# A change to a kernel

A Trainium2 kernel in raw Bass. Each change is traced through the code before it is run; then its result is given, and at the end why.

## The inputs

From the reference program:

~~~python
D_MODEL = 1024
BATCH = 1
SEQ = 1024
DEPTH = 1
DEC_BATCH = 8
DEC_SEQ = 4
PAST_LEN = 256
PAGE_SIZE = 128
HEAD_DIM = 64
W_FOX = D_MODEL // 4
W_NSA = D_MODEL // 4
W_HG = D_MODEL // 2
H_FOX = W_FOX // HEAD_DIM
H_NSA = W_NSA // HEAD_DIM
DK_HG = 128
DV_HG = 128
H_HG = W_HG // DV_HG
N_NSA_BRANCH_KV = 6
P_IN = 3 * W_FOX + H_FOX + W_NSA + N_NSA_BRANCH_KV * HEAD_DIM + 3 * H_NSA + 2 * H_HG * DK_HG + 2 * W_HG
Q_BLOCK = 128
FOX_FGATE_BIAS = 4.0
CMP_LEN = 32
CMP_STRIDE = 16
CMP_HIDDEN = 128
SLC_LEN = 64
SLC_TOPN = 16
N_LOCAL_FORCED = 2
WINDOW = 512
N_BUCKETS = 32
MAX_DIST = 128
HG_CHUNK = 64
N_EXPERTS = 16
N_GROUPS = 4
E_PER_GROUP = N_EXPERTS // N_GROUPS
TOPK = 2
D_EXPERT = 256
ALPHA = (2 * DEPTH) ** 0.25
BETA = (8 * DEPTH) ** -0.25
EPS = 1e-5
NEG = -1e30
BIG = 1e30
TINY = 1e-30
F32 = jnp.float32
kernel_name = 'hybrid_fox_nsa_hgrn2_grouped_moe_step'
~~~

The reference program's inputs, by name, type and shape:

~~~text
x_prompt: float32 [1, 1024, 1024]
x_sample: float32 [8, 4, 1024]
cache_fox_kv: float32 [1, 20, 128, 2, 4, 64]
cache_fox_logf: float32 [1, 20, 128, 4]
cache_nsa_kv: float32 [1, 20, 128, 4, 64]
state_nsa_win: float32 [1, 8, 256, 2, 64]
state_hgrn: float32 [1, 8, 4, 128, 128]
page_table: int32 [8, 2]
ln_in_g: float32 [1024]
ln_in_b: float32 [1024]
w_in: float32 [1, 1024, 3472]
b_in: float32 [1, 3472]
hg_lb_logits: float32 [1, 512]
hg_norm_g: float32 [1, 128]
nsa_cmp_w1: float32 [1, 2, 32, 64, 128]
nsa_cmp_w2: float32 [1, 2, 128, 64]
nsa_cmp_pe: float32 [1, 2, 32, 64]
rel_bias_table: float32 [32, 4]
w_out: float32 [1, 1024, 1024]
ln1_g: float32 [1, 1024]
ln1_b: float32 [1, 1024]
router_w: float32 [1024, 16]
router_bias: float32 [16]
exp_w1: float32 [1, 16, 1024, 256]
exp_w3: float32 [1, 16, 1024, 256]
exp_w2: float32 [1, 16, 256, 1024]
ln2_g: float32 [1, 1024]
ln2_b: float32 [1, 1024]
~~~

## The kernel

This version passes the check below. Parts that the changes do not touch are left out, as marked.

~~~python
import math
from contextlib import ExitStack
import numpy as np
import concourse.bass as bass
from concourse import mybir
F32 = mybir.dt.float32
I32 = mybir.dt.int32
ALU = mybir.AluOpType
ACT = mybir.ActivationFunctionType
AXX = mybir.AxisListType.X
P = 128
D = 1024
NC = D // P
SEQ = 1024
DB, DS = 8, 4
NS = DB * DS
NTOK = SEQ + NS
NT = 9
# ... lines 19 to 23 left out
HR = 64
HALVES = NE + (2 * NTOK - NE) // HR
SEG = HALVES // 4
TILES = HALVES // 2
SLOTS = HALVES * HR
NLIM = -(-NTOK // HR)
assert HALVES == 4 * SEG
ALPHA = 2 ** 0.25
EPS = 1e-5
# ... lines 33 to 41 left out
SLCW, WINW = 1151, 767
STRIPW = SLCW + WINW
HALF_GELU = NCMP + DB * NCMPS
# ... lines 45 to 50 stand in the diff
    return P if t < 8 else NS
def bucket(n):
    return n if n < 16 else min(31, 16 + int(np.float32(math.log(n / 16)) / math.log(8) * 16 + 1e-6))
CONST = {}
def shape_constants():
    parts, at = [], 0
    def put(name, a):
        nonlocal at
        full = np.zeros((P, a.shape[1]), np.float32)
# ... lines 60 to 71 left out
    q_of, bk = i // 32, i % 32
# ... lines 73 to 94 left out
    put("iota", np.tile(np.arange(P) * 1.0, (P, 1)))
    tokens = np.arange(NT)[None, :] * P + i[:, None]
    put("token_id", np.tile(np.where(tokens < NTOK, tokens, 0), (1, 2)))
# ... lines 98 to 118 left out
        self.nc, self.ctx, self.known = nc, ctx, known
        self.sems, self.count, self.at = {}, {}, {}
# ... lines 121 to 131 left out
class Engine:
    def __init__(self, ev, e, name):
        self.ev, self.e, self.name, self.jobs = ev, e, name, {}
    def stage(self, name):
        self.key = f"{name}_by_{self.name}"
    def at(self, event):
        key, n = self.ev.known[event] if self.ev.known else ("counting", 1)
        return self.ev.sem(key), n
    def own(self):
        return self.ev.sem(self.last), self.ev.count[self.last]
    def done(self, *events):
        self.last = self.key
        return self.ev.add(self.key, 1, events)
    def moved(self, key, event=None):
        return self.ev.add(key, 16, [event or key])
    def free(self, ring):
        n, depth = self.jobs.get(ring, -1) + 1, len(self.banks[ring])
        return self.at(("drained", ring, n - depth) if n >= depth else "ident_in")
    def emptied(self, ring):
        return self.at(("drained", ring, self.jobs[ring]))
    def bank(self, ring):
        n = self.jobs[ring] = self.jobs.get(ring, -1) + 1
        return self.banks[ring][n % len(self.banks[ring])]
    def filled(self, ring, *events):
        return self.done(("filled", ring, self.jobs[ring]), *events)
    def full(self, ring):
        return self.at(("filled", ring, self.jobs.get(ring, -1) + 1))
    def job(self, ring):
        return self.bank(ring)
    def drained(self, ring, *events):
        return self.done(("drained", ring, self.jobs[ring]), *events)
# ... lines 163 to 166 left out
def program(nc, ctx, I, O_, known):
    ev = Events(nc, ctx, known)
    arena = ctx.enter_context(nc.sbuf_tensor("arena", [P, 53200], F32))
    banks = {r: [ctx.enter_context(nc.psum_tensor(f"{r}{n}", [P, 512], F32))[:, :] for n in range(4)] for r in ("vec", "act")}
# ... lines 171 to 174 left out
    class Zone:
        def __init__(self, at):
            self.at = at
        def take(self, n, *shape, dt=F32):
            a = arena[:, self.at:self.at + n]
            self.at += n
            assert self.at <= 53200, self.at
            if dt is not F32:
                a = a.bitcast(dt)
            if len(shape) == 1:
                a = a.rearrange("p (a b) -> p a b", a=shape[0])
            if len(shape) == 2:
                a = a.rearrange("p (a b c) -> p a b c", a=shape[0], b=shape[1])
            return a
    def skew(base, offset, *dims):
        return bass.AP(base.tensor, base.offset + offset, [list(base.ap[0])] + [list(d) for d in dims])
    z = Zone(0)
    consts = z.take(CW)
# ... lines 193 to 199 stand in the diff
    fkv8, nkvg8 = z.take(512), z.take(400)
    GI = z.take(8 * 16, 8)
    pt_sb, tabX = z.take(16, dt=I32), z.take(H)
# ... lines 203 to 205 left out
    z = Zone(top)
# ... lines 207 to 260 left out
    X = z.take(NT * D, NT)
# ... lines 262 to 267 left out
    Ss = [zs.take(SK) for _ in range(4)]
    PTs = [zs.take(3 * (P + 16), 3) for _ in range(4)]
    fox_sums, sparse_sums = zs.take(512), zs.take(P)
    sg, sm, ss, gsel = zs.take(12), zs.take(8), zs.take(8), zs.take(4)
    assert zs.at <= attention_end, (zs.at, attention_end)
    x1T = z.take(NC * NTOK, NC)
# ... lines 274 to 280 stand in the diff
    rs, csum = zr.take(NT * NE, NT), zr.take(10 * NE, 10)
    KK = zk.take(DB * PAST, DB, NP)
    rb, rm, r1, r2, slot = (zr.take(NT * NE, NT) for _ in range(5))
# ... lines 284 to 287 left out
    c12, s12 = zr.take(2 * NT, 2), zr.take(2 * NT, 2)
    s_int, ek_int, change_int = zr.take(2 * NT, 2, dt=I32), zr.take(HALVES, dt=I32), zr.take(HALVES, dt=I32)
    row_of, tile_of, row_token = zr.take(2 * NT), zr.take(2 * NT), zr.take(TILES, dt=I32)
    row_int, tile_int = zr.take(2 * NT, dt=I32), zr.take(2 * NT, dt=I32)
    zi, zx = Zone(z.at), Zone(z.at)
    in_row, in_tile = zi.take(2 * NT * HR, 2 * NT), zi.take(2 * NT * HALVES, 2 * NT)
    rcmp = zi.take(HALVES * NE, HALVES)
# ... lines 295 to 301 stand in the diff
    ysb = [zy.take(D, 2) for _ in range(2)]
    w_blocks = [[(0, HQ + h * P, P), (P, HF + h * P, P), (2 * P, HG + h * P, P), (3 * P, HI + h * P, P)] for h in range(H)]
    w_blocks.append([x for h in range(H) for x in ((h * P, FQ + h * HD, HD), (h * P + HD, NQ + h * HD, HD))])
    w_blocks.append([(0, FK, 512)])
    w_blocks.append([(0, NKV, 396), (396, FF, 4)])
# ... lines 307 to 312 left out
    PAIRS = [(h, i, kinds) for h in range(H) for i in range(8) for kinds in (("fox", "slc"), ("win", "cmp"))]
    def unit_keys(kind, i):
        if kind == "cmp":
            return 0, min(8 * i + 7, NCMP), 1
        first = max(0, i - 4) if kind == "win" else 0
# ... lines 318 to 326 left out
    def bias_pieces(h, i, kind, a, n):
        first, L, _ = unit_keys(kind, i)
# ... lines 329 to 334 left out
        if kind == "win":
            blocks = local_blocks(i)[a > 0]
            return [(0, n, skew(strip_w[h % 2], WIN - P * i + blocks[0] * P, [2 * P, len(blocks)], [1, P]))]
# ... lines 338 to 340 left out
    def score_tiles(d):
        return Sw[d // 2 % 2] if d % 2 else S[d // 2 % 2]
    def turned_tiles(d):
# ... lines 344 to 349 stand in the diff
    x1_rows = nc.dram_tensor("x1_rows", (NTOK, D), F32, kind="Internal").ap()
    y_rows = nc.dram_tensor("y_rows", (SLOTS, D), F32, kind="Internal").ap()
    block = ctx.enter_context(nc.Block())
    def bcast(src, n):
        return bass.AP(src.tensor, src.offset, [[0, P], [1, n]])
    def after(k, n):
        return not isinstance(k, int) or k >= n
# ... lines 357 to 366 left out
    def _(e):
        E = Engine(ev, e, "sync")
        xp, xs = I["x_prompt"][0], I["x_sample"].rearrange("b t d -> (b t) d")
        for t in range(NT):
            e.dma_start(X1[:rows(t), t, :], xp[t * P:(t + 1) * P] if t < 8 else xs).then_inc(*E.moved(f"x{t}_in"))
            if t == 2:
                e.dma_start(ident, I["consts"][:, 0:P]).then_inc(*E.moved("ident_in"))
# ... lines 374 to 379 left out
        def load_w(k):
# ... lines 381 to 383 left out
            for a, c, n in ([w_blocks[0][x] for x in (1, 0, 2, 3)] if k == 0 else w_blocks[k]):
                e.dma_start(dst[:, :, a:a + n], w_view[:, :, c:c + n]).then_inc(*(E.moved(f"w{k % 2}_in", ("w_in", k)) if k else E.moved(f"first{a // P}_in", ("w_in", 0, a // P))))
        load_w(0)
        e.dma_start(consts[:, P:], I["consts"][:, P:]).then_inc(*E.moved("consts_in"))
        e.dma_start(ln_g, bcast(I["ln_in_g"], D)).then_inc(*E.moved("ln_in"))
        e.dma_start(ln_b, bcast(I["ln_in_b"], D)).then_inc(*E.moved("ln_in"))
# ... lines 390 to 399 left out
        e.wait_ge(*E.at("strip rows"))
        e.dma_start(strip_row, strip_tmp[0:H, :]).then_inc(*E.moved("strips_out", "strips stored"))
        load_w(1)
        e.wait_ge(*E.at("x_spill"))
        e.wait_ge(*E.at("strips stored"))
        for h in range(H):
            e.dma_start(strip_rows[h], bcast(strip_row[h], STRIPW)).then_inc(*E.moved("strips_spread", "strips spread"))
# ... lines 407 to 450 left out
        def load_wo(half, chunks):
            cols, name = slice(half * 512, half * 512 + 512), f"wo{half}_in"
            if chunks.start < 4:
                e.dma_start(Wo[half][0:64, chunks, :], wo_rows[0][:, chunks, cols]).then_inc(*E.moved(name))
                e.dma_start(Wo[half][64:128, chunks, :], wo_rows[1][:, chunks, cols]).then_inc(*E.moved(name))
            else:
                e.dma_start(Wo[half][:, chunks, :], wo_rows[2][:, chunks.start - 4:chunks.stop - 4, cols]).then_inc(*E.moved(name))
# ... lines 458 to 461 left out
        e.dma_start(ln_g, bcast(I["ln1_g"][0], D)).then_inc(*E.moved("ln1_in"))
        e.dma_start(ln_b, bcast(I["ln1_b"][0], D)).then_inc(*E.moved("ln1_in"))
# ... lines 464 to 474 left out
        def load_residual(t):
            e.dma_start(X[:rows(t), t, :], x_spill[:rows(t), t * D:(t + 1) * D]).then_inc(*E.moved(f"xres{t}_in"))
        load_residual(0)
        load_residual(1)
        for n in range(DB * NP):
            e.dma_start(skew(FoxK[:, n // NP, n % NP, :], 0, [DB * NP * 256, 2], [1, 256]), kvp[page_of(n)].rearrange("a p k x -> p (a k) x")).then_inc(*E.moved("fox_cache_in"))
# ... lines 481 to 490 left out
        e.wait_ge(*E.at("x1 normalised"))
        e.dma_start(ln_g, bcast(I["ln2_g"][0], D)).then_inc(*E.moved("ln2_in"))
        e.dma_start(ln_b, bcast(I["ln2_b"][0], D)).then_inc(*E.moved("ln2_in"))
        e.wait_ge(*E.at("experts known"))
# ... lines 495 to 502 left out
        e.wait_ge(*E.at("changes known"))
        def next_gate_up(j, p):
            first, second = ((stream, expert_at(stream, j), fresh_at(stream, j)) for stream in (p, 2 + p))
# ... lines 506 to 508 left out
        def next_down(j, p):
            first, second = ((stream, expert_at(stream, j), fresh_at(stream, j)) for stream in (p, 2 + p))
            e.wait_ge(msem["dn_filled"], 4 * j + 2 * p - 2)
            for stream, expert, fresh in (first, second):
# ... lines 513 to 516 left out
        with e.Fori(2, SEG) as j:
            next_gate_up(j, 0)
            next_down(j - 1, 1)
# ... lines 520 to 529 stand in the diff
        E = Engine(ev, e, "tensor")
        E.banks = banks
        mm = e.matmul
        E.stage("p1")
# ... lines 534 to 586 left out
        for n, piece in enumerate(pieces_of(0)):
            if n < 3:
                e.wait_ge(*E.at(("xT ready", n)))
# ... lines 590 to 744 left out
        def scores(d):
            h, i, kinds = PAIRS[d]
            for j, a, n in score_chunks(i, kinds):
                kind = kinds[j]
                first, L, nb = unit_keys(kind, i)
# ... lines 750 to 760 left out
        def transposes(d):
            h, i, kinds = PAIRS[d]
            e.wait_ge(*E.at(("probs", d)))
            for j, kind in enumerate(kinds):
                _, L, nb = unit_keys(kind, i)
# ... lines 766 to 772 left out
        def values(d):
# ... lines 774 to 784 left out
            else:
                bk = E.banks["summed"][0]
                first, L, nb = unit_keys("win", i)
# ... lines 788 to 1027 left out
        bk = E.bank("vec")
        n = NT * NE
        mm(bk[:, 0:n], C["before"], rm.rearrange("p t n -> p (t n)"), start=True, stop=False)
        mm(bk[:, 0:n], ones, csum[:, 0:NT, :].rearrange("p t n -> p (t n)"), start=False, stop=True)
        mm(bk[:, n:n + NE], ones, csum[:, NT, :], start=True, stop=True).then_inc(*E.filled("vec"))
        e.wait_ge(*E.free("vec"))
        bk = E.bank("vec")
        for x in range(2 * NT):
            e.wait_ge(*E.at(("rows placed", x // NT)))
# ... lines 1037 to 1042 stand in the diff
                e.wait_ge(msem["xt_by_act"], k)
                e.wait_ge(msem["xt_by_vec"], k)
            for half in range(2):
                for c in range(4):
                    last = e.transpose(xt_bank[half][:, c * P:(c + 1) * P], xg[buffer][:, 4 * half + c, :], ident)
                last.then_inc(msem["xt_filled"], 1)
        def turn_hidden(k, b):
# ... lines 1050 to 1052 left out
            e.transpose(ht_bank[:, P:2 * P], hid[b][:, P:2 * P], ident).then_inc(msem["ht_filled"], 1)
# ... lines 1054 to 1065 left out
        def down(k, j, p):
# ... lines 1067 to 1069 left out
            for half, done in enumerate(("y_left", "y_right")):
                e.wait_ge(msem[done], k + 1)
                for f in range(2):
                    for g in range(2):
                        o, slot = slice(HR * g, HR * g + HR), (2 * g + p + 1) % 4
                        last = mm(dn_bank[half][o], hT[p][:, f, o], Wd[:, slot, f, half * 512:(half + 1) * 512], start=f == 0, stop=f == 1)
                last.then_inc(msem["dn_filled"], 1)
# ... lines 1077 to 1082 stand in the diff
            gate_up(2 * i + 1, i, 1)
            down(2 * i, i, 0)
            turn_rows(2 * i + 3, 1, 1 if odd else 3)
            turn_hidden(2 * i + 1, 1)
            gate_up(2 * i + 2, i + 1, 0)
            down(2 * i + 1, i, 1)
        two_tiles(0, False)
        with e.Fori(0, SEG // 2 - 1) as i:
            two_tiles(2 * i + 1, True)
            two_tiles(2 * i + 2, False)
        turn_hidden(TILES - 2, 0)
        gate_up(TILES - 1, SEG - 1, 1)
# ... lines 1095 to 1113 stand in the diff
        E.banks = banks
        act = e.activation
        def roots(g):
            r = rstd[:, GROUPS[g][0]:GROUPS[g][-1] + 1]
            e.wait_ge(*E.at(("variances", "ln0", g)))
            act(r, r, ACT.Sqrt).then_inc(*E.done(("rstd", "ln0", g)))
        def turned(g, rings=("vec", "act")):
            a, n = GROUPS[g][0] * P, sum(rows(t) for t in GROUPS[g])
            for c in range(NC):
                ring = "act" if c % 2 else "vec"
                if ring in rings:
                    e.wait_ge(*E.full(ring))
                    bk = E.job(ring)
                    act(xT[:, c, a:a + n], bk[:, 0:n], ACT.Identity, bias=lncol[:, 1, c:c + 1], scale=lncol[:, 0, c:c + 1]).then_inc(*E.drained(ring, ("xT ready", g)))
# ... lines 1128 to 1134 left out
        e.wait_ge(*E.at(("eps", 0)))
        act(rstd[:, 0:1], eps_col, ACT.Sqrt).then_inc(*E.done("root table"))
        for a in range(0, STRIPW, 512):
# ... lines 1138 to 1140 left out
            act(strip_tmp[0:H, a:a + n], bk[0:H, 0:n], ACT.Identity, scale=-1.0).then_inc(*E.drained("act", "strip rows"))
# ... lines 1142 to 1150 left out
        def projected(k, m, third):
# ... lines 1152 to 1154 left out
            if k < H:
                dst = (HQs, HZ, HY)[m][k % 2]
                act(dst[:, a:a + n], bk[:, 0:n], ACT.Identity, bias=bcol[:, 4 * m + k:4 * m + k + 1]).then_inc(*E.drained("act", ("projected", k, m)))
# ... lines 1158 to 1163 left out
            last.then_inc(*E.drained("act", "QT ready"))
        def softplus(h):
# ... lines 1166 to 1168 left out
            act(ke, ke, ACT.Exp, scale=-1.0).then_inc(*E.done())
            e.wait_ge(*E.own())
            act(ke, ke, ACT.Ln, bias=1.0).then_inc(*E.done(("softplus", h)))
# ... lines 1172 to 1246 left out
        act(LF, LF, ACT.Exp, scale=-1.0).then_inc(*E.done())
        e.wait_ge(*E.own())
        act(LF, LF, ACT.Ln, bias=1.0).then_inc(*E.done("fox softplus"))
# ... lines 1250 to 1266 left out
        def sums(d):
            h, i, _ = PAIRS[d]
# ... lines 1269 to 1271 left out
        for it in range(n + 3):
# ... lines 1273 to 1278 left out
            if 0 <= d < n:
                h, i, kinds = PAIRS[d]
                for j, kind in enumerate(kinds):
                    _, L, nb = unit_keys(kind, i)
# ... lines 1283 to 1292 left out
            if it < n:
                h, i, kinds = PAIRS[it]
                for j, kind in enumerate(kinds):
                    _, L, _ = unit_keys(kind, i)
# ... lines 1297 to 1300 left out
        def rstd_of(tag, t):
            r = rstd[:rows(t), t:t + 1]
            e.wait_ge(*E.at(("variance", tag, t)))
            act(r, r, ACT.Ln).then_inc(*E.done())
            e.wait_ge(*E.own())
            act(r, r, ACT.Exp, scale=-0.5).then_inc(*E.done(("rstd", tag, t)))
# ... lines 1307 to 1316 left out
        def sample_exps():
            for k in range(4):
                e.wait_ge(*E.at(("sample scores", k)))
                x = Ss[k][:, 0:(SK if k < 3 else NCMPS)]
                act(x, x, ACT.Exp, bias=sm[:, k:k + 1], accum_out=ss[:, k:k + 1]).then_inc(*E.done(("sample exp", k)))
        def sample_probs_turned():
            for k in range(4):
                e.wait_ge(*E.full("act"))
                bk = E.job("act")
                if k < 3:
                    e.copy(PTs[k][:, 0:2, 0:P], bk[:, 0:2 * P].rearrange("p (c n) -> p c n", c=2)).then_inc(*E.done())
                    e.copy(PTs[k][:NS, 2, 0:P], bk[:NS, 2 * P:3 * P]).then_inc(*E.drained("act"))
# ... lines 1329 to 1375 left out
        def gate_exp(k, b):
# ... lines 1377 to 1379 left out
            act(eb[b], gu_bank[b][:, 0:FE], ACT.Exp, scale=-1.0).then_inc(msem["exp_done"], 1)
        def hidden_turned(k, b):
            e.wait_ge(msem["ht_filled"], k + 1)
            e.copy(hT[b], ht_bank[:, 0:2 * P].rearrange("p (c n) -> p c n", c=2)).then_inc(msem["ht_done"], 1)
        e.wait_ge(*E.at("row tokens"))
# ... lines 1385 to 1404 stand in the diff
        E.banks = banks
        tt, ts, stt, cp = e.tensor_tensor, e.tensor_scalar, e.scalar_tensor_tensor, e.tensor_copy
        def transposed(dst, tag, tiles=range(NT)):
            for t in tiles:
                r = rows(t)
                e.wait_ge(*E.full("vec"))
                bk = E.job("vec")
# ... lines 1412 to 1417 stand in the diff
                r = rows(t)
                e.wait_ge(*E.at(f"x{t}_in"))
                for half in range(2):
                    e.bn_stats(stats[:r, t, 6 * half:6 * half + 6], X1[:r, t, 512 * half:512 * half + 512]).then_inc(*E.done())
            e.wait_ge(*E.own())
            for t in tiles:
                r = rows(t)
                e.bn_aggr(mv[:r, t, :], stats[:r, t, :]).then_inc(*E.done())
# ... lines 1426 to 1429 left out
            ts(r, mv[:, tiles[0]:tiles[-1] + 1, 1], EPS, None, ALU.add).then_inc(*E.done(("variances", "ln0", g)))
            e.wait_ge(*E.at(("rstd", "ln0", g)))
            e.reciprocal(r, r).then_inc(*E.done())
            e.wait_ge(*E.own())
            for t in tiles:
                x, r = X1[:rows(t), t, :], rows(t)
                ts(x, x, mv[:r, t, 0:1], rstd[:r, t:t + 1], ALU.subtract, ALU.mult).then_inc(*E.done(("x normal", t)))
        e.wait_ge(*E.at("ln_in"))
        def gain_and_shift(g):
            e.wait_ge(*E.at(("x transposed pe", g)))
            for t in GROUPS[g]:
                x, r = X1[:rows(t), t, :], rows(t)
                tt(x, x, ln_g[:r], ALU.mult).then_inc(*E.done())
                e.wait_ge(*E.own())
                tt(x, x, ln_b[:r], ALU.add).then_inc(*E.done(("x scaled", t)))
# ... lines 1445 to 1449 left out
        for c in range(0, NC, 2):
            e.wait_ge(*E.full("vec"))
            bk = E.job("vec")
            ts(xT[:, c, a:a + n], bk[:, 0:n], lncol[:, 0, c:c + 1], lncol[:, 1, c:c + 1], ALU.mult, ALU.add).then_inc(*E.drained("vec", "xT by vec"))
# ... lines 1454 to 1460 left out
        e.memset(skew(reset, 0, [P, 8]), 0.0).then_inc(*E.done())
        e.memset(skew(reset, SEQ, [DS, DB]), 0.0).then_inc(*E.done())
        e.wait_ge(*E.at("attn_in"))
        ts(bcolq[:, 1, :], bcolq[:, 0, :], -HD ** -0.5, None, ALU.mult).then_inc(*E.done())
        e.wait_ge(*E.own())
        ts(bcolq[:, 0, :], bcolq[:, 0, :], HD ** -0.5, None, ALU.mult).then_inc(*E.done("bcolq ready"))
# ... lines 1467 to 1469 left out
        for h in range(H):
# ... lines 1471 to 1475 left out
            stt(lev[0], hz, 0.0, ke, ALU.min, ALU.subtract).then_inc(*E.done())
            e.wait_ge(*E.own())
            tt(hk, lev[0], hz, ALU.subtract).then_inc(*E.done(("g-z", h)))
# ... lines 1479 to 1710 left out
        def add_halves(d):
            h, i, _ = PAIRS[d]
# ... lines 1713 to 1721 left out
        for it in range(n + 3):
# ... lines 1723 to 1775 left out
        def sample_scores():
            e.wait_ge(*E.own())
            for k in range(4):
                w = SK if k < 3 else NCMPS
                bias = f_bias if k == 0 else s_bias[:, 0:SK] if k < 3 else s_bias[:, SK:SKC]
# ... lines 1781 to 1843 left out
        def step(ins, *ev_):
            ins.then_inc(*E.done(*ev_))
            e.wait_ge(*E.own())
# ... lines 1847 to 1853 left out
        def route(tiles):
# ... lines 1855 to 1871 left out
            limit = gm_.rearrange("p t g -> p (t g)").unsqueeze(2).to_broadcast([P, 4 * n, 4])
# ... lines 1873 to 1923 left out
        bk = E.job("vec")
# ... lines 1925 to 1937 left out
        tt(slot, bk[:, 0:NT * NE].rearrange("p (t n) -> p t n", n=NE), cnt.unsqueeze(1).to_broadcast(b3), ALU.add).then_inc(*E.drained("vec"))
# ... lines 1939 to 1943 left out
        i18 = s_int.rearrange("p n t -> p (n t)")
        step(cp(i18, s18))
        for dst, whole, op, by in ((tile_of, tile_int, ALU.logical_shift_right, 6), (row_of, row_int, ALU.bitwise_and, HR - 1)):
            step(ts(whole, i18, by, None, op))
            step(cp(dst, whole))
        for n in range(2):
            x = slice(n * NT, (n + 1) * NT)
            for dst, width, at in ((in_tile, HALVES, tile_of), (in_row, HR, row_of)):
                w = [P, NT, width]
                step(tt(dst[:, x], C["iota"][:, 0:width].unsqueeze(1).to_broadcast(w), at[:, x].unsqueeze(2).to_broadcast(w), ALU.is_equal))
                if dst is in_tile:
                    step(tt(dst[:, x], dst[:, x], C["token_id"][:, x].unsqueeze(2).to_broadcast(w), ALU.mult))
            E.ev.at[("rows placed", n)] = (E.key, E.ev.count[E.key])
        step(tt(change[:, 1:], ek[:, 1:], ek[:, 0:HALVES - 1], ALU.not_equal))
        step(cp(change_int[:, 1:], change[:, 1:]), "changes known")
        e.wait_ge(*E.full("vec"))
        bk = E.job("vec")
# ... lines 1961 to 1966 stand in the diff
        step(tt(rt1, c12[:, 0, :], c12[:, 1, :], ALU.add))
        step(ts(rt1, rt1, TINY, None, ALU.max))
        step(e.reciprocal(rt1, rt1))
        step(stt(c12, c12, 1 / ALPHA, rt1.unsqueeze(1).to_broadcast([P, 2, NT]), ALU.mult, ALU.mult), "weights known")
        def rows_turned(k, b):
# ... lines 1972 to 1974 left out
            cp(xgT[b][:, 4:8, :], xt_bank[1].rearrange("p (c n) -> p c n", c=4)).then_inc(msem["xt_by_vec"], 1)
        def silu(k, b):
            g, u = gu_bank[b][:, 0:FE], gu_bank[b][:, FE:]
            e.wait_ge(msem["exp_done"], k + 1)
            ts(eb[b], eb[b], 1.0, None, ALU.add).then_inc(msem["silu_steps"], 1)
            e.wait_ge(msem["silu_steps"], 3 * k + 1)
            e.reciprocal(eb[b], eb[b]).then_inc(msem["silu_steps"], 1)
            e.wait_ge(msem["silu_steps"], 3 * k + 2)
            tt(eb[b], eb[b], g, ALU.mult).then_inc(msem["silu_steps"], 1)
            e.wait_ge(msem["silu_steps"], 3 * k + 3)
            tt(hid[b], eb[b], u, ALU.mult).then_inc(msem["hidden_done"], 1)
        def output(k, b, buffer):
            rows_ = xg[buffer].rearrange("p c n -> p (c n)")
            if after(k, 2):
                e.wait_ge(msem[f"y{b}_stored"], 16 * k - 16 * b)
# ... lines 1990 to 2036 stand in the diff
        tt = e.tensor_tensor
        e.dma_start(tab33[0:32, :], I["rel_bias_table"]).then_inc(*E.moved("tab_in"))
        e.dma_start(tab33[32:33, :], I["masked_row"]).then_inc(*E.moved("tab_in"))
        e.dma_start(onehot[0:33, :], I["bucket_rows"]).then_inc(*E.moved("tab_in"))
        for t in range(NT):
            e.wait_ge(*E.at(("x scaled", t)))
            e.dma_start(x_spill[:rows(t), t * D:(t + 1) * D], X1[:rows(t), t, :]).then_inc(*E.moved("x_spill"))
        E.stage("hgrn")
        for h in range(H):
# ... lines 2046 to 2057 left out
            e.dma_start(O_["new_hgrn_p"][0, 0, h], Sall[:, 8, :]).then_inc(*E.moved("hgrn_out", ("states stored", h)))
            e.wait_ge(*E.at(("new states", h)))
            e.dma_start(O_["new_hgrn_s"][0, :, h].rearrange("b d v -> d b v"), VM).then_inc(*E.moved("hgrn_out", ("states stored", h)))
        E.stage("p2b")
        for b in range(DB):
            e.dma_start(O_["new_nsa_win_s"][0, b, 0:PAST - DS].rearrange("t k d -> t (k d)"), I["state_nsa_win"][0, b, DS:].rearrange("t k d -> t (k d)")).then_inc(*E.moved("kv_out"))
        e.wait_ge(*E.at("fkv ready"))
        e.wait_ge(*E.at("nkvg ready"))
        e.wait_ge(*E.at("LF ready"))
        e.dma_start(O_["new_fox_kv_p"][0, 0].rearrange("(t p) k h d -> p t (k h d)", p=P), fkv).then_inc(*E.moved("kv_out"))
        e.dma_start(O_["new_nsa_kv_p"][0, 0].rearrange("(t p) k d -> p t (k d)", p=P), nkvg[:, :, 0:256]).then_inc(*E.moved("kv_out"))
        e.dma_start(O_["new_nsa_win_p"][0, 0].rearrange("(t p) k d -> p t (k d)", p=P), nkvg[:, 4:8, 256:384]).then_inc(*E.moved("kv_out"))
        e.dma_start(O_["new_fox_logf_p"][0, 0].rearrange("(t p) h -> p t h", p=P), LF[:, 0:8, :]).then_inc(*E.moved("kv_out"))
        e.dma_start(O_["new_fox_kv_s"][0].rearrange("b t k h d -> (b t) (k h d)"), fkv8[:NS]).then_inc(*E.moved("kv_out"))
        e.dma_start(O_["new_nsa_kv_s"][0].rearrange("b t k d -> (b t) (k d)"), nkvg8[:NS, 0:256]).then_inc(*E.moved("kv_out"))
        e.dma_start(O_["new_fox_logf_s"][0].rearrange("b t h -> (b t) h"), LF[:NS, 8, :]).then_inc(*E.moved("kv_out"))
        for b in range(DB):
            e.dma_start(O_["new_nsa_win_s"][0, b, PAST - DS:].rearrange("t k d -> t (k d)"), nkvg8[DS * b:DS * b + DS, 256:384]).then_inc(*E.moved("kv_out"))
        E.stage("attn")
        for d, (h, i, kinds) in enumerate(PAIRS):
            if d % 16 == 0:
                if h == 0:
                    e.wait_ge(*E.at(("cumf", h)))
                    tt(foxdiag[h % 2], cumf[h % 2].rearrange("p (t k) -> p t k", t=8), C["diagmask"].unsqueeze(1).to_broadcast([P, 8, P]), ALU.add).then_inc(*E.done(("foxdiag", h)))
            if d % 16 == 9 and h + 1 < H:
                e.wait_ge(*E.at(("cumf", h + 1)))
                tt(foxdiag[(h + 1) % 2], cumf[(h + 1) % 2].rearrange("p (t k) -> p t k", t=8), C["diagmask"].unsqueeze(1).to_broadcast([P, 8, P]), ALU.add).then_inc(*E.done(("foxdiag", h + 1)))
# ... lines 2085 to 2087 left out
        e.wait_ge(*E.at(("states stored", H - 1)))
        for x in (QS, QSall, QN, LFn, *(p[:, :, P:] for p in PTs)):
            e.memset(x, 0.0).then_inc(*E.done("sample zeros"))
        E.stage("moe")
        for t in range(NT):
            e.wait_ge(*E.at(("x1", t)))
            e.dma_start(x1_rows[t * P:t * P + rows(t)], X[:rows(t), t, :]).then_inc(*E.moved("x1_stored", "x1 stored"))
        def fetch(k):
            e.indirect_dma_start(xg[k % 4].rearrange("p c n -> p (c n)"), None, x1_rows,
                                 bass.IndirectOffsetOnAxis(ap=row_token[:, k % 2 * SEG + k // 2:k % 2 * SEG + k // 2 + 1], axis=0)).then_inc(msem[f"x{k % 2}_loaded"], 16)
        def store(k):
            e.wait_ge(msem["y_left"], k + 2)
            e.wait_ge(msem["y_right"], k + 2)
# ... lines 2101 to 2106 stand in the diff
        fetch(1)
        for k in range(TILES):
# ... lines 2109 to 2130 stand in the diff
           ("new_hgrn_p", (1, 1, H, P, P)), ("new_fox_kv_s", (1, DB, DS, 2, H, HD)), ("new_fox_logf_s", (1, DB, DS, H)),
           ("new_nsa_kv_s", (1, DB, DS, 4, HD)), ("new_nsa_win_s", (1, DB, PAST, 2, HD)), ("new_hgrn_s", (1, DB, H, P, P))]
def kernel(**inputs):
# ... lines 2134 to 2138 left out
    known = None
    for _ in range(2):
        nc = bacc.Bacc("TRN2", target_bir_lowering=False, num_devices=1)
        t_in = {n: nc.dram_tensor(f"in_{n}", a.shape, mybir.dt.from_np(a.dtype), kind="ExternalInput").ap() for n, a in arrays.items()}
        t_out = {n: nc.dram_tensor(f"out_{n}", s, F32, kind="ExternalOutput").ap() for n, s in OUTPUTS}
        known = build(nc, t_in, t_out, known)
    r = run_bass_kernel_spmd(nc, [{f"in_{n}": a for n, a in arrays.items()}], core_ids=[0])
    return tuple(r.results[0][f"out_{n}"] for n, _ in OUTPUTS)
~~~

## The check

Each version is built for the chip and then run in the instruction-level simulator with its race detector on. The run must end, and the outputs must be finite and agree with the reference within bounds. A version can fail by a data race, a semaphore race, a deadlock, NaN or inf, wrong values, a read of memory that it has not written, or a refusal by the build. The simulator fills memory that was never written with NaN and refuses most reads of bytes that still belong to an earlier tile.

## Change 1, to the kernel above

~~~diff
--- before.py
+++ after.py
@@ -45,6 +45,7 @@
 GELU = 2 * HALF_GELU
 WINDOWS = NTOK // 16 + 16 * DB - 1
 ROUTED = (range(0, 4), range(4, 6), range(6, 9))
+FIRST = 17
 SK = PAST + NS
 SKC = SK + NCMPS
 def rows(t):
@@ -193,7 +194,7 @@
     C = {n: consts[:, a:a + w] for n, (a, w) in CONST.items()}
     ident, ones = C["ident"], C["ones"]
     ln_g, ln_b = z.take(D), z.take(D)
-    eps_col = z.take(1)
+    eps_col, eps_out = z.take(1), z.take(1)
     stats, mv, rstd = z.take(NT * 12, NT), z.take(NT * 2, NT), z.take(NT)
     LF, GT, tmp9 = z.take(NT * 4, NT), z.take(NT * 12, NT), z.take(NT * 16, NT)
     QTs = z.take(H * NS, H)
@@ -274,7 +275,7 @@
     Wgu = Zone(z.at - 4096).take(4 * NC * 512, 4, NC)
     z.take(3 * NC * 512)
     Wd = Zone(body - 4 * NTOK).take(4 * 2 * D, 4, 2)
-    gathered = Zone(z.at - 12288).take(8 * D, 8)
+    pair = [[X[:, 4 + 2 * (n % 2) + m, :] if n < 7 else X[:, 2 * (n - 7) + m, :] for m in range(2)] for n in range(NT)]
     rbias, rw = zr.take(NE), zr.take(NC * 32, NC)
     zk = Zone(53200 - DB * PAST)
     assert zr.at <= zk.at
@@ -295,7 +296,13 @@
     hid, hT = [zx.take(FE) for _ in range(2)], [zx.take(2 * P, 2) for _ in range(2)]
     eb = [zx.take(FE) for _ in range(2)]
     xg = [X[:, n, :].rearrange("p (c n) -> p c n", c=NC) for n in range(4)]
-    weigh = zx.take(2 * NT * P, 2, NT)
+    in_turn, before_it, upto = (zx.take(TILES * 8, TILES) for _ in range(3))
+    in_place, ordered = zx.take(8 * P, 8), zx.take(8 * 40, 8, 5)
+    marks = ordered.rearrange("p t v n -> p (t v n)")[:, 0:TILES * 8]
+    turn, over_turn, totals, starts = zx.take(2 * NT), zx.take(2 * NT), zx.take(TILES), zx.take(TILES)
+    last_turn, place, place_tile, place_row = (zx.take(8) for _ in range(4))
+    place_int, tile8_int, row8_int = (zx.take(8, dt=I32) for _ in range(3))
+    order_int, order_c = zx.take(24, 3, dt=I32), zx.take(16, 2)
     assert zx.at <= attention_end + NC * D + 824
     zy = Zone(body + 4 * NTOK + NT * D)
     xgT = [zy.take(D, NC) for _ in range(2)]
@@ -344,6 +351,7 @@
         return PTw if d % 2 else PT
     xt_bank, ht_bank = (banks["act"][0], banks["vec"][0]), banks["act"][1]
     gu_bank, dn_bank = (banks["vec"][1], banks["vec"][2]), (banks["act"][2], banks["vec"][3])
+    order_bank = banks["act"][3]
     msem = {n: ctx.enter_context(nc.semaphore(f"moe_{n}")) for n in
             ("x0_loaded", "x1_loaded", "gu0_loaded", "gu1_loaded", "gu2_loaded", "gu3_loaded", "d0_loaded", "d1_loaded", "d2_loaded", "d3_loaded", "xt_filled", "xt_by_act", "xt_by_vec", "gu_filled", "exp_done",
              "silu_steps", "hidden_done", "ht_filled", "ht_done", "dn_filled", "y_left", "y_right", "y0_stored", "y1_stored")}
@@ -520,10 +528,10 @@
             next_gate_up(j, 1)
             next_down(j, 0)
         next_down(SEG - 1, 1)
-        yp, ys = O_["y_prompt"][0], O_["y_sample"].rearrange("b t d -> (b t) d")
-        for t in range(NT):
-            e.wait_ge(*E.at(("y normalised", t)))
-            e.dma_start(yp[t * P:(t + 1) * P] if t < 8 else ys, X[:rows(t), t, :]).then_inc(*E.moved("y_out"))
+        e.wait_ge(*E.at(("y normalised", 8)))
+        e.dma_start(O_["y_sample"].rearrange("b t d -> (b t) d"), pair[8][1][:NS]).then_inc(*E.moved("y_out"))
+        for n in range(6, 8):
+            e.wait_ge(*E.at(("rows out", n)))
         e.wait_ge(*E.at("y_out"))
     @block.tensor
     def _(e):
@@ -1037,6 +1045,12 @@
             for g in range(2):
                 last = mm(bk[HR * g:HR * g + HR, 0:TILES], in_row[:, x, :], in_tile[:, x, TILES * g:TILES * (g + 1)], start=x == 0, stop=x == 2 * NT - 1)
         last.then_inc(*E.filled("vec"))
+        e.wait_ge(*E.emptied("act"))
+        e.wait_ge(*E.at("turns counted"))
+        n = TILES * 8
+        mm(order_bank[:, 0:n], C["before"], in_turn.rearrange("p k t -> p (k t)"), start=True, stop=False)
+        mm(order_bank[:, 0:n], ones, before_it.rearrange("p k t -> p (k t)"), start=False, stop=True)
+        mm(order_bank[:, n:n + TILES], ones, upto[:, :, 7], start=True, stop=True).then_inc(*E.done("turns summed"))
         def turn_rows(k, b, buffer):
             e.wait_ge(msem[f"x{b}_loaded"], 8 * k - 8 * b + 16)
             if after(k, 1):
@@ -1077,6 +1091,10 @@
         turn_rows(0, 0, 0)
         turn_rows(1, 1, 1)
         gate_up(0, 0, 0)
+        e.wait_ge(*E.at("places known"))
+        for t in range(8):
+            last = mm(order_bank[:, 256:296], in_place[:, t, :], ordered[:, t].rearrange("p v n -> p (v n)"), start=t == 0, stop=t == 7)
+        last.then_inc(*E.done("order known"))
         def two_tiles(i, odd):
             turn_rows(2 * i + 2, 0, 0 if odd else 2)
             turn_hidden(2 * i, 0)
@@ -1095,19 +1113,6 @@
         down(TILES - 2, SEG - 1, 0)
         turn_hidden(TILES - 1, 1)
         down(TILES - 1, SEG - 1, 1)
-        E.stage("combine")
-        e.wait_ge(*E.at("weights spread"))
-        e.wait_ge(msem["y_right"], TILES + 1)
-        for t in range(NT):
-            r = rows(t)
-            e.wait_ge(*E.at(("gathered", t)))
-            for half in range(2):
-                o = slice(half * 512, half * 512 + 512)
-                e.wait_ge(*E.free("vec"))
-                bk = E.bank("vec")
-                for n in range(2):
-                    last = mm(bk[:r], weigh[:r, n, t, 0:r], gathered[:r, 2 * (t % 4) + n, o], start=n == 0, stop=n == 1)
-                last.then_inc(*E.filled("vec", ("combined", t)))
     @block.scalar
     def _(e):
         E = Engine(ev, e, "scalar")
@@ -1385,20 +1390,33 @@
         rows_turned(0, 0)
         rows_turned(1, 1)
         gate_exp(0, 0)
+        def deviation(n):
+            r = P if n < 8 else NS
+            e.wait_ge(*E.at(("variance", "ln2", n)))
+            act(rstd[:r, n:n + 1], mv[:r, n, 1:2], ACT.Sqrt, bias=eps_out[:r]).then_inc(*E.done(("deviation", n)))
         def two_tiles(i):
             for b in range(2):
                 k = 2 * i + 1 + b
                 rows_turned(k + 1, b)
                 hidden_turned(k - 1, b)
+                if isinstance(k, int) and k >= FIRST + 2:
+                    deviation(k - FIRST - 2)
                 gate_exp(k, 1 - b)
         two_tiles(0)
-        with e.Fori(1, TILES // 2 - 1) as i:
+        with e.Fori(1, FIRST // 2 + 1) as i:
+            two_tiles(i)
+        for i in range(FIRST // 2 + 1, TILES // 2 - 1):
             two_tiles(i)
         hidden_turned(TILES - 2, 0)
+        deviation(TILES - FIRST - 3)
         gate_exp(TILES - 1, 1)
         hidden_turned(TILES - 1, 1)
-        for t in range(NT):
-            rstd_of("ln2", t)
+        for n in range(TILES - FIRST - 2, NT):
+            if n >= 6:
+                r, scale = (P, order_c[:, 0, n:n + 1]) if n < 8 else (NS, c12[:NS, 0, n:n + 1])
+                e.wait_ge(*E.at(("gathered", n)))
+                act(pair[n][0][:r], pair[n][0][:r], ACT.Copy, scale=scale).then_inc(*E.done(("first weighed", n)))
+            deviation(n)
     @block.vector
     def _(e):
         E = Engine(ev, e, "vector")
@@ -1412,6 +1430,7 @@
                 cp(dst[:, 0:4, t * P:t * P + r], bk.rearrange("p (c n) -> p c n", c=4)[:, :, 0:r]).then_inc(*E.drained("vec", tag))
         E.stage("ln0")
         e.memset(eps_col, EPS).then_inc(*E.done(("eps", 0)))
+        e.memset(eps_out, EPS / ALPHA ** 2).then_inc(*E.done(("eps", 1)))
         e.memset(mv, 1.0).then_inc(*E.done())
         for g, tiles in enumerate(GROUPS):
             for t in tiles:
@@ -1961,6 +1980,19 @@
         cp(row_token, bk[:, 0:TILES]).then_inc(*E.drained("vec", "row tokens"))
         for n in ("hidden_done", "ht_done", "y_left", "y_right"):
             e.sem_inc(msem[n], 1)
+        step(ts(over_turn, tile_of, float(SEG), 1.0 - 2 * SEG, ALU.is_ge, ALU.mult))
+        step(stt(turn, tile_of, 2.0, over_turn, ALU.mult, ALU.add))
+        for limit, less in ((2 * SEG, 2 * SEG + 1), (3 * SEG, 2 * SEG - 1)):
+            step(ts(over_turn, tile_of, float(limit), -float(less), ALU.is_ge, ALU.mult))
+            step(tt(turn, turn, over_turn, ALU.add))
+        step(tt(last_turn, turn[:, 0:8], turn[:, NT:NT + 8], ALU.max))
+        e.memset(marks, 1.0).then_inc(*E.done())
+        e.wait_ge(*E.own())
+        e.memset(skew(marks, 0, [8, TILES]), 0.0).then_inc(*E.done())
+        w = [P, TILES, 8]
+        step(tt(in_turn, C["iota"][:, 0:TILES].unsqueeze(2).to_broadcast(w), last_turn.unsqueeze(1).to_broadcast(w), ALU.is_equal))
+        step(e.tensor_tensor_scan(upto.rearrange("p k t -> p (k t)"), marks, in_turn.rearrange("p k t -> p (k t)"), 0.0, ALU.mult, ALU.add))
+        step(tt(before_it, upto, in_turn, ALU.subtract), "turns counted")
         for n, r in enumerate((r1, r2)):
             step(tt(rb, r, rs, ALU.mult))
             step(e.tensor_reduce(c12[:, n, :], rb, AXX, ALU.add))
@@ -1990,47 +2022,74 @@
             for half, done in enumerate(("y_left", "y_right")):
                 e.wait_ge(msem["dn_filled"], 2 * k + 1 + half)
                 stt(ysb[b][:, half, :], rows_[:, half * 512:half * 512 + 512], ALPHA, dn_bank[half], ALU.mult, ALU.add).then_inc(msem[done], 1)
+        def places():
+            w = [P, TILES, 8]
+            e.wait_ge(*E.at("turns summed"))
+            step(cp(totals, order_bank[:, TILES * 8:TILES * 9]))
+            step(e.tensor_tensor_scan(starts, ones[:, 0:TILES], totals, 0.0, ALU.mult, ALU.add))
+            step(tt(starts, starts, totals, ALU.subtract))
+            step(tt(before_it, order_bank[:, 0:TILES * 8].rearrange("p (k t) -> p k t", t=8), starts.unsqueeze(2).to_broadcast(w), ALU.add))
+            step(tt(before_it, before_it, in_turn, ALU.mult))
+            step(e.tensor_reduce(place, before_it.rearrange("p k t -> p t k"), AXX, ALU.add))
+            step(cp(place_int, place))
+            step(ts(tile8_int, place_int, 7, None, ALU.logical_shift_right))
+            step(ts(row8_int, place_int, P - 1, None, ALU.bitwise_and))
+            step(cp(place_tile, tile8_int))
+            step(cp(place_row, row8_int))
+            w = [P, 8, P]
+            step(tt(in_place, C["iota"].unsqueeze(1).to_broadcast(w), place_row.unsqueeze(2).to_broadcast(w), ALU.is_equal))
+            w = [P, 8, 8]
+            for v, column in enumerate((C["token_id"], s12[:, 0], s12[:, 1], c12[:, 0], c12[:, 1])):
+                step(tt(ordered[:, :, v, :], C["iota"][:, 0:8].unsqueeze(1).to_broadcast(w), place_tile.unsqueeze(2).to_broadcast(w), ALU.is_equal))
+                step(tt(ordered[:, :, v, :], ordered[:, :, v, :], column[:, 0:8].unsqueeze(2).to_broadcast(w), ALU.mult))
+            E.ev.at["places known"] = (E.key, E.ev.count[E.key])
+        def finish(n):
+            r = P if n < 8 else NS
+            a, b = (x[:r] for x in pair[n])
+            c = order_c[:, :, n:n + 1] if n < 8 else c12[:NS, :, n:n + 1]
+            e.wait_ge(*E.at(("gathered", n)))
+            if n < 6:
+                step(ts(a, a, c[:, 0], None, ALU.mult))
+            else:
+                e.wait_ge(*E.at(("first weighed", n)))
+            step(stt(b, b, c[:, 1], a, ALU.mult, ALU.add))
+            for half in range(2):
+                e.bn_stats(stats[:r, n, 6 * half:6 * half + 6], b[:, 512 * half:512 * half + 512]).then_inc(*E.done())
+            e.wait_ge(*E.own())
+            step(e.bn_aggr(mv[:r, n, :], stats[:r, n, :]), ("variance", "ln2", n))
+            if n == 0:
+                e.wait_ge(*E.at("ln2_in"))
+            step(stt(b, b, mv[:r, n, 0:1], ln_g[:r], ALU.subtract, ALU.mult))
+            e.wait_ge(*E.at(("deviation", n)))
+            step(e.reciprocal(rstd[:r, n:n + 1], rstd[:r, n:n + 1]))
+            step(stt(b, b, rstd[:r, n:n + 1], ln_b[:r], ALU.mult, ALU.add), ("y normalised", n))
         rows_turned(0, 0)
         rows_turned(1, 1)
+        places()
         silu(0, 0)
+        e.wait_ge(*E.at("order known"))
+        step(cp(order_int, order_bank[:, 256:280].rearrange("p (v n) -> p v n", v=3)))
+        step(cp(order_c, order_bank[:, 280:296].rearrange("p (v n) -> p v n", v=2)), "order ready")
         def two_tiles(i, odd):
             for b in range(2):
                 k = 2 * i + 1 + b
                 rows_turned(k + 1, b)
+                if isinstance(k, int) and k >= FIRST + 2:
+                    finish(k - FIRST - 2)
                 silu(k, 1 - b)
                 output(k - 1, b, 2 * odd + b)
         two_tiles(0, False)
-        with e.Fori(0, TILES // 4 - 1) as i:
+        with e.Fori(0, FIRST // 4) as i:
             two_tiles(2 * i + 1, True)
             two_tiles(2 * i + 2, False)
+        for i in range(FIRST // 2 + 1, TILES // 2 - 1):
+            two_tiles(i, i % 2 == 1)
+        finish(TILES - FIRST - 3)
         silu(TILES - 1, 1)
         output(TILES - 2, 0, 2)
         output(TILES - 1, 1, 3)
-        E.stage("combine")
-        def last_step(t):
-            x, r = X[:rows(t), t, :], rows(t)
-            e.wait_ge(*E.at(("rstd", "ln2", t)))
-            stt(x, x, rstd[:r, t:t + 1], ln_b[:r], ALU.mult, ALU.add).then_inc(*E.done(("y normalised", t)))
-        e.wait_ge(*E.at("ln2_in"))
-        for t in range(NT):
-            r, sums = rows(t), []
-            for half in range(2):
-                e.wait_ge(*E.full("vec"))
-                sums.append(E.job("vec"))
-                e.bn_stats(stats[:r, t, 6 * half:6 * half + 6], sums[half][:r]).then_inc(*E.done())
-            e.wait_ge(*E.own())
-            e.bn_aggr(mv[:r, t, :], stats[:r, t, :]).then_inc(*E.done())
-            e.wait_ge(*E.own())
-            ts(rstd[:r, t:t + 1], mv[:r, t, 1:2], EPS / ALPHA ** 2, None, ALU.add).then_inc(*E.done(("variance", "ln2", t)))
-            E.jobs["vec"] -= 1
-            for half in range(2):
-                o = slice(half * 512, half * 512 + 512)
-                stt(X[:r, t, o], sums[half][:r], mv[:r, t, 0:1], ln_g[:r, o], ALU.subtract, ALU.mult).then_inc(*E.drained("vec"))
-                E.jobs["vec"] += 1 - half
-            e.wait_ge(*E.own())
-            if t:
-                last_step(t - 1)
-        last_step(NT - 1)
+        for n in range(TILES - FIRST - 2, NT):
+            finish(n)
     @block.gpsimd
     def _(e):
         E = Engine(ev, e, "gpsimd")
@@ -2101,6 +2160,15 @@
             for g in range(2):
                 at = HR * ((2 * g + k % 2) * SEG + k // 2)
                 e.dma_start(y_rows[at:at + HR].rearrange("p (c n) -> p c n", c=2), ysb[k % 2][HR * g:HR * g + HR]).then_inc(msem[f"y{k % 2}_stored"], 16)
+        def stored(k):
+            for m in (k - 1, k):
+                e.wait_ge(msem[f"y{m % 2}_stored"], 32 * (m // 2 + 1))
+        def gather(n, r, slots):
+            for m in range(2):
+                e.indirect_dma_start(pair[n][m][:r], None, y_rows, bass.IndirectOffsetOnAxis(ap=slots[:r, m, n:n + 1], axis=0)).then_inc(*E.moved(f"gather{n % 2}", ("gathered", n)))
+        def scatter(n):
+            e.wait_ge(*E.at(("y normalised", n)))
+            e.indirect_dma_start(O_["y_prompt"][0], bass.IndirectOffsetOnAxis(ap=order_int[:, 0, n:n + 1], axis=0), pair[n][1], None).then_inc(*E.moved(f"scatter{n % 2}", ("rows out", n)))
         e.wait_ge(*E.at("row tokens"))
         e.wait_ge(*E.at("x1 stored"))
         fetch(0)
@@ -2109,22 +2177,27 @@
             if k + 2 < TILES:
                 e.wait_ge(msem["xt_filled"], 2 * k + 2)
                 fetch(k + 2)
+            if k >= FIRST + 3:
+                scatter(k - FIRST - 3)
+            if k == FIRST + 1:
+                e.wait_ge(*E.at("order ready"))
+            if k >= FIRST + 1:
+                stored(k - 2)
+                if k >= FIRST + 3:
+                    e.wait_ge(*E.at(("rows out", k - FIRST - 3)))
+                gather(k - FIRST - 1, P, order_int[:, 1:3])
             if k:
                 store(k - 1)
-            if k == 3:
-                e.wait_ge(*E.at("weights known"))
-            if 3 <= k < 3 + NT:
-                for n in range(2):
-                    e.tensor_scalar(weigh[:, n, k - 3, :], ident, c12[:, n, k - 3:k - 2], None, ALU.mult).then_inc(*E.done("weights spread"))
+        scatter(TILES - FIRST - 3)
         store(TILES - 1)
-        for b in range(2):
-            e.wait_ge(msem[f"y{b}_stored"], 32 * (TILES // 2))
-        for t in range(NT):
-            if t >= 4:
-                e.wait_ge(*E.at(("combined", t - 4)))
-            for n in range(2):
-                e.indirect_dma_start(gathered[:rows(t), 2 * (t % 4) + n, :], None, y_rows,
-                                     bass.IndirectOffsetOnAxis(ap=s_int[:rows(t), n, t:t + 1], axis=0)).then_inc(*E.moved(f"gather{t % 4}", ("gathered", t)))
+        e.wait_ge(*E.at(("rows out", TILES - FIRST - 3)))
+        stored(TILES - 2)
+        gather(TILES - FIRST - 1, P, order_int[:, 1:3])
+        stored(TILES - 1)
+        gather(TILES - FIRST, P, order_int[:, 1:3])
+        gather(NT - 1, NS, s_int)
+        for n in range(TILES - FIRST - 2, NT - 1):
+            scatter(n)
     return dict(ev.at)
 OUTPUTS = [("y_prompt", (1, SEQ, D)), ("y_sample", (DB, DS, D)), ("new_fox_kv_p", (1, 1, SEQ, 2, H, HD)),
            ("new_fox_logf_p", (1, 1, SEQ, H)), ("new_nsa_kv_p", (1, 1, SEQ, 4, HD)), ("new_nsa_win_p", (1, 1, WIN, 2, HD)),
~~~

### Trace

1. Hunks in order.
   - FIRST=17. `eps_out` is one extra float. `pair` (X slots 4..7, then 0..3) replaces `gathered`. zx loses `weigh` and gains the ordering buffers. `order_bank` = act[3].
   - sync: writes y_sample and waits for the last scatters.
   - tensor: counting matmuls, ordering matmuls, combine removed.
   - scalar: `deviation`, a shortened Fori, a tail.
   - vector: turns, `places`, `finish`, a shortened Fori.
   - gpsimd: `stored`, `gather` on semaphores gather0/1, `scatter` on scatter0/1.

2. Constants. NTOK=1056 and HALVES=16+2096//64=48, taking NE=16 as the E=16 routing implies. SEG=12, TILES=24. TILES-FIRST-3=4, so `finish(0..4)` run in the tile sequence and 5..8 after it.

3. Space. `weigh` took 2\*9\*128=2304 floats. The new names take 576+1024+320+84+32+24+40=2100, so the zx bound loosens. `eps_out` adds one float.

4. Aliasing of zx with zi (`in_tile`, `rcmp`). Could `in_turn` overwrite `in_tile` while the PE reads it? The vector writes `in_turn` after `cp(row_token, bk[:, 0:TILES])`, which follows the filled matmul that reads `in_tile`. `rcmp` is vector scratch, and the later steps wait on their own increments. Closed.

5. Turn arithmetic. Tile k holds halves `(2 * g + k % 2) * SEG + k // 2`.
   - Half 12: 24-23=1. Half 24: 48-23-25=0. Half 36: 72-23-25-23=1. Half 47: 94-71=23. All agree with the store addresses.
   - `marks` is zero at each multiple of 8, so the scan restarts per turn and `upto` is an inclusive count. `before` plus `ones` gives the rank inside a turn, and `starts` gives the offset. `place` runs 0..1023.

6. Does gather(0) read only stored slots? At k=18, `stored(16)` waits for y1 ≥ 256 and y0 ≥ 288, so tiles 0..16 are in. Tokens whose last turn is 17 or more take at most 7\*128=896 slots, so at least 128 of the 1024 tokens end earlier. Each later n gains 128. gather(6) follows tile 22 and gather(7) tile 23. Closed by counting.

7. PSUM. act[3] is outside the MoE bank assignments printed. `E.emptied("act")` precedes the first matmul. The totals group starts after the count group has stopped, and the Trainium skill's PSUM page says a first-matmul flag clears bits, not data. The 256:296 group waits for "places known", after the vector's reads; the vector then waits for "order known". No two engines are in the bank together.

8. Operands. `tensor_tensor_scan`, shifts and compares run on the vector with at most one PSUM tensor input. The `ordered` columns are token_id, two slots and two weights; `c12` is final before `places()`. Order columns 256:280 and 280:296 match 3\*8 and 2\*8.

9. Loops. Scalar: Fori i=1..8, then 9 and 10, so k=19..22 give deviation 0..3, with 4 after. Vector: Fori 0..3 covers i=1..8, then 9 (odd) and 10. Parities match.

10. Deadlock?
   - k=19: finish(0) needs gather(0), issued at gpsimd k=18 after store(16), which needs output(16), done earlier. deviation(0) follows hidden_turned(18), which needs silu(18), also earlier.
   - k=21: finish(2) needs gather(2), issued at gpsimd k=20 after rows out 0 and stored(18); output(18) ran after finish(0).
   - End: silu(23) needs gate_exp(23), which follows deviation(4), fed by finish(4)'s variance. No cycle.

11. Slot reuse in X. gather(n) for n=2..5 waits `("rows out", k - FIRST - 3)`, that is n-2; gather(6) waits for rows out 4. gather(7) and gather(8) write X slots 0..3, the xg buffers. `store(23)` waited for y_left and y_right ≥ 25, so output(23) has read them. Closed.

12. Scatter semaphores. Each scatter n ≤ 6 is followed by a wait for its value before the next on the same semaphore up to n=4. scatter(5) and scatter(7) share scatter1, but only the total of scatter1 is awaited after that, by sync. Closed.

13. Gather semaphores, two DMAs of 16 each per n. gather0 carries n=0,2,4,6,8 with values 32, 64, 96, 128, 160; gather1 carries 1,3,5,7. Can gather(n+2) be in flight while a wait for n is pending? For n+2 ≤ 6, gather(n+2) follows rows out n, which follows `finish(n)`. So those are ordered.

14. gather(7) against gather(5), value 96 on gather1. The vector waits for 96 only in finish(5), after output(23). gpsimd issues gather(7) after `stored(TILES - 1)`. That store was issued after gather(5) on the same queue. The Trainium skill (DMA: Bandwidth & Descriptors) says a SWDGE DMA posts its increment from all 16 engines, each strongly ordered after that engine's earlier writes. So tile 23's full count implies that gather(5) has landed, arguably closing this pair.

15. gather(8) against gather(6), value 128 on gather0. The lines are `gather(TILES - FIRST - 1, ...)`, `stored(TILES - 1)`, `gather(TILES - FIRST, ...)`, `gather(NT - 1, NS, s_int)`. gather(6) is issued after store(23), so that store's count does not cover it. No line on gpsimd waits for ("gathered", 6). gather(8) therefore goes out with gather(6) possibly in flight, both on gather0.

16. Who waits for 128? `finish(6)` on the vector and `act(pair[n][0][:r], ...)` for n=6 on the scalar. The 32 increments from 96 to 128 should come from gather(6), yet gather(8)'s engines may supply some. The same skill page names this case: two DMAs in flight sharing one semaphore let a wait pass early, because engines finish independently; same-queue issue does not order the 16 engines. The removed code used four semaphores and waited for ("combined", t - 4) before reuse; that guard is gone for this pair.

17. Remaining places. Sync's y_sample write waits for y normalised 8, and final waits cover both scatter totals. `ln2_in` is awaited at n=0. `eps_out` is written in ln0, long before use; the printed scalar lines give only eps 0 an explicit wait, but the chain through later vector events covers it.

18. Weighing. Arithmetic, space, banks and deadlock close. The fault met is the gather0 wait at 128, which gather(8)'s increments can help meet. Data may still arrive in time on one schedule, but nothing orders the two DMAs. The forecast is a semaphore race; the main doubt is whether the detector treats one Pool queue's DMAs as ordered.

Verdict before the run: it fails with a semaphore race (chance of passing: 32 in 100).

### Result

The version failed with a semaphore race.

~~~text
SemaphoreRace: Activation (I-8267) waits for semaphore $203 gather0 >= 128, which can be met by Pool (I-11856) (incremented it to 112), Pool (I-11859) (incremented it to 128) and also by Pool (I-11870) (incremented it to 144), Pool (I-11873) (incremented it to 160): on hardware the wait may pass after either.
~~~

## Trying a fix

Steps 15 and 16 found this: gather(6) raises `gather0` to 112 and 128, gather(8) to 144 and 160, while Activation waits for 128. Separate counters are one cure for gathers possibly in flight together; `n % 4` also separates gather(5) from gather(7), without holding back either gather.

~~~diff
--- before.py
+++ after.py
@@ -2166,5 +2166,5 @@
         def gather(n, r, slots):
             for m in range(2):
-                e.indirect_dma_start(pair[n][m][:r], None, y_rows, bass.IndirectOffsetOnAxis(ap=slots[:r, m, n:n + 1], axis=0)).then_inc(*E.moved(f"gather{n % 2}", ("gathered", n)))
+                e.indirect_dma_start(pair[n][m][:r], None, y_rows, bass.IndirectOffsetOnAxis(ap=slots[:r, m, n:n + 1], axis=0)).then_inc(*E.moved(f"gather{n % 4}", ("gathered", n)))
         def scatter(n):
             e.wait_ge(*E.at(("y normalised", n)))
~~~

Gathers 6 and 7 become the last on `gather2` and `gather3`. Gather 8 reuses `gather0` only after `("rows out", 4)`, which follows `finish(4)` and its wait for 64. Two semaphores are added, but the change dropped two "combine" stages, so that count should fit. The remaining risk is a hidden second fault, perhaps gathers or scatters judged to overlap other DMAs on `y_rows` or `y_prompt`; it looks smaller than the chance of passing. Chance of passing: 82 in 100.

The patched version passed the check.

The run confirms that `gather{n % 4}` cures the fault in the simulator; it was not run on a chip. No wait is added, so the overlap of the last gathers stays. The price is two semaphore names. The separation of gathers 5 and 7 was not tested alone: the message did not name that pair. The feared clashes on `y_rows` and `y_prompt` did not show, and the check met no other fault.

## Why change 1 failed

When DMAs share a semaphore, an uncounted increment is safe only if it is ordered after the wait, or after the increments that the wait counts. Gather(8) had neither order. The Trainium skill's page DMA: Bandwidth & Descriptors asks for one semaphore per in-flight slot. Before the change, ("combined", t - 4) came from matmuls that had waited for ("gathered", t - 4). On a chip, pair[6] could be scaled before all its rows had landed (not run).

The trace in hindsight. The forecast was right, and by the real cause: steps 15 and 16 decided it. Step 2 rested on a left-out line for NE.

The doubt in step 18, whether the detector orders one Pool queue's DMAs, is settled for gathers 6 and 8: queue order alone did not satisfy it. Step 14's pair is not in the message, and on the account of strongly ordered increments that step 14 gives, its argument holds: tile 23's full count is awaited before gather(7) goes out, and each engine's increment in that count lands after the engine's earlier writes. The patched version separates that pair all the same, so its run does not test the argument.

To carry over. When DMAs share a semaphore, take each wait on it, the tail after the loop included, and check that every increment it does not count is ordered after that wait or after the increments it counts; issue order on one queue alone gives neither.
